# A change to a kernel

A Trainium2 kernel in raw Bass. Each change is traced through the code before it is run; then its result is given, and at the end why.

## The inputs

From the reference program:

~~~python
D_MODEL = 1024
BATCH = 1
SEQ = 256
DEPTH = 2
MEM_TOKENS = 256
GRID_W = 64
A_HEADS = 4
A_HEAD_DIM = D_MODEL // 8
A_WIDTH = A_HEADS * A_HEAD_DIM
A_CONV = 5
A_CHUNK = 128
B_HEADS = 8
B_HEAD_DIM = D_MODEL // 16
B_WIDTH = B_HEADS * B_HEAD_DIM
NA_ROWS = 8
NA_COLS = 16
C_HEADS = 8
C_HEAD_DIM = D_MODEL // 16
C_WIDTH = C_HEADS * 2 * C_HEAD_DIM
Q_BLOCK = 128
X_HEADS = 4
X_HEAD_DIM = D_MODEL // X_HEADS
FFN_HIDDEN = -(-8 * D_MODEL // (3 * 256)) * 256
ROPE_THETA = 10000.0
LN_EPS = 1e-5
DEEPNORM_ALPHA = (2 * DEPTH) ** 0.25
DEEPNORM_BETA = (8 * DEPTH) ** -0.25
N_EVEN = (DEPTH + 1) // 2
N_ODD = DEPTH // 2
EVEN_IN = 4 * A_WIDTH + 4 * A_HEADS + 3 * B_WIDTH
STATE_NEG = -1e30
MEM_LEN = 256
BLOCK_Q = 128
H_A = 8
DH_A = 64
DC_A = 128
H_IDX = 8
DH_IDX = 64
TOPK_MAX = 256
H_SB = 8
DH_SB = 64
C_CONV = 512
CONV_W = 3
W_A = H_A * DH_A
W_SB = H_SB * DH_SB
W_BRANCH = 512
N_BRANCH = 3
H_X = 4
DH_X = 128
D_FF = 2816
N_BUCKETS = 32
MAX_DISTANCE = 128
N_LN = 4
def setup_inputs(seed=0):
    out = dict(first_inputs(seed))
    for name, value in second_inputs(seed + 1).items():
        if name != "x":
            out[name + "_2"] = value
    return out
def setup_inputs(seed=0):
    import zlib
    import numpy as np
    out = dict(_drawn_inputs(seed))
    spreads = {}
    factors = {'even_rpb': 8.0,
     'odd_lambda': 6.864,
     'odd_subln_g': 7.336,
     'b_gate_2': 8.0,
     'kv_norm_g_2': 8.0,
     'rel_bias_2': 8.0}
    for name, (base, spread) in spreads.items():
        noise = np.random.default_rng([zlib.crc32(name.encode()), seed]).standard_normal(out[name].shape)
        drawn = base * np.exp(spread * noise) if base else spread * noise
        out[name] = __import__('jax').numpy.asarray(drawn.astype(out[name].dtype))
    for name, factor in factors.items():
        out[name] = (out[name] * factor).astype(out[name].dtype)
    return out
~~~

## The kernel

This version passes the check below. Parts that the changes do not touch are left out, as marked.

~~~python
from contextlib import ExitStack
import numpy as np
import concourse.bass as bass
from concourse import mybir
F32 = mybir.dt.float32
F32R = mybir.dt.float32r
ALU = mybir.AluOpType
ACT = mybir.ActivationFunctionType
AX = mybir.AxisListType.X
P = 128
D = 1024
KC = D // P
S = 256
TB = S // P
TILE = 2048
RAW, PARTS = 3, 3
# ... lines 17 to 72 left out
def program(nc, ctx, A, out, LAST=14):
    def sb(name, shape, dt=F32, on=None):
        return (on or ctx).enter_context(nc.sbuf_tensor(name, shape, dt))
# ... lines 76 to 80 left out
    st = ExitStack()
# ... lines 82 to 86 left out
    st = ExitStack()
    btab = sb("btab", [8, 512], F32, st)
    st.close()
    st = ExitStack()
    gs = sb("gs", [P, 8, 512], F32, st)
    st.close()
    oh = sb("oh", [P, KC, S], F32R)
    ol = sb("ol", [P, KC, S], F32R)
# ... lines 95 to 100 left out
    st = ExitStack()
# ... lines 102 to 104 left out
    prob = sb("prob", [P, 2, 512])
    probT = sb("probT", [P, 2, 512])
    logit = sb("logit", [P, 2, 512])
# ... lines 108 to 114 left out
    st = ExitStack()
# ... lines 116 to 121 left out
    st = ExitStack()
# ... lines 123 to 130 left out
    st = ExitStack()
# ... lines 132 to 138 left out
    st = ExitStack()
# ... lines 140 to 160 left out
    st = ExitStack()
    pad_a = sb("pad_a", [P, 768 + KC * S], F32, st)
    cm = sb("cm", [P, 2, 2, 4, P], F32, st)
    st.close()
    st = ExitStack()
    oc = sb("oc", [P, 1152], F32, st)
    rq = sb("rq", [P, 16, S], F32, st)
    rt = sb("rt", [P, 3, 512], F32, st)
    rs = sb("rs", [P, 2, 512], F32, st)
    dv = sb("dv", [P, TB, D], F32, st)
# ... lines 171 to 177 stand in the diff
    sb("gap_sc", [P, 1536 - 3 * W3], F32, st)
    tge = sb("tge", [P, P], F32, st)
    qaT = sb("qaT", [P, 4, S], F32, st)
    iqT = sb("iqT", [P, 4, S], F32, st)
    ikT = sb("ikT", [P, S], F32, st)
    ckn = sb("ckn", [P, TB, P], F32, st)
    ckT = sb("ckT", [P, S], F32, st)
    iw = sb("iw", [P, TB, 8], F32, st)
# ... lines 186 to 201 left out
    keys_of = (slice(0, P), slice(P, W3))
# ... lines 203 to 206 left out
    rpb_d = nc.dram_tensor("rpb_rows", [64, 8 * 7 * P], F32, kind="Internal").ap()
    row_d = nc.dram_tensor("bias_row", [8, 512], F32, kind="Internal").ap()
    bias_d = nc.dram_tensor("bias_rows", [P, 8 * 512], F32, kind="Internal").ap()
# ... lines 210 to 215 left out
    def sig(name):
        if name not in named:
            named[name] = sem(name)
        return named[name]
    weight_tiles = []
    ring = []
# ... lines 222 to 226 left out
    turn = {"acc": 0, "work": 0}
# ... lines 228 to 241 left out
    def open_gate(k):
        return gs[:, k // 2 + 4 * (k % 2), :] if k < 8 else prob[:, k % 2, :]
# ... lines 244 to 259 left out
    def part_of(n, low):
# ... lines 261 to 263 left out
        if slot == "side":
            return (oh, ol)[low][:, :, :].rearrange("p k s -> p (k s)")[:, 0:nk * w]
# ... lines 266 to 286 left out
    def _(pe):
        owed = [0]
        counted = [0]
        def mm(o, a, b, start, stop, full=None, transpose=False):
# ... lines 291 to 295 left out
            elif owed[0]:
                ins.then_inc(sig("weights_used"), owed[0])
                counted[0] += owed[0]
                owed[0] = 0
        def take(name, ring="work", frees=1):
            b = turn[ring] % 4 + (4 if ring == "work" else 0)
            turn[ring] += 1
            if given[b]:
                pe.wait_ge(bank_free[b], given[b])
            given[b] += frees
            uses[b] += 1
            assert name not in where, name
            where[name] = [b, uses[b], 0, given[b]]
            return ps[b]
        def await_read(*names):
            for name in names:
                pe.wait_ge(bank_free[where[name][0]], where[name][3])
# ... lines 313 to 340 left out
        def await_parts(n=None):
            await_halves(pe, len(halves) if n is None else n)
        def proj_T(name, pieces, nk, sh, sl, k0=0, ring="work", frees=1):
# ... lines 344 to 367 left out
        def to_T(name, src, ring="work"):
# ... lines 369 to 381 left out
        def mem_to_T(j):
            mem_no[0] += 1
            pe.wait_ge(sig("mem_loaded"), 16 * mem_no[0])
            for t in range(TB):
                for half in range(2):
                    to_T(("memT", j, t, half), (mem_x if j == 4 else mem_n)[:, t, half * 512:half * 512 + 512])
                    parts(("memT", j, t, half))
        def y_tile(j, W, half, k0, kc):
            if k0 == 0:
                for t in range(TB):
                    take(("y", j, t, half), "acc")
            return weights([W[k0 * P:min(k0 + 4, kc) * P, half * 512:half * 512 + 512]], min(4, kc - k0))
        def y_products(j, t, half, k0, kc, sh, sl, tile, ks=None, need=None):
            h, l = tile
            name = ("y", j, t, half)
            o = ps[where[name][0]]
            for k in ks or range(k0, min(k0 + 4, kc)):
                if need:
                    need(k + 1)
                tok = slice(t * P, t * P + P)
                three(o[:, :], sh[:, k, tok], sl[:, k, tok], h[:, k - k0, :], l[:, k - k0, :], k == 0, k == kc - 1,
                      name if k == kc - 1 else None)
# ... lines 404 to 408 left out
        def out_proj(j, W, kc, sh, sl, need=None, steps=None):
# ... lines 410 to 477 left out
        def enter(i, tiles):
            kind, _, layer, _ = SUB[i]
            views = []
            for t in range(TB):
                await_parts()
# ... lines 483 to 518 left out
        def cross_kv(j):
            _, blk, layer, _ = SUB[j]
            _, _, wkv, _, c = cross_of(blk, layer)
            await_parts()
            def values(half, k0):
# ... lines 524 to 539 left out
        def single_cross(j):
            _, blk, layer, _ = SUB[j]
            _, wq, wkv, wo, _ = cross_of(blk, layer)
            await_parts()
# ... lines 544 to 546 left out
            base = len(halves)
# ... lines 548 to 567 left out
            out_proj(j, wo, 4, oh, ol, need=lambda k: await_parts(base + k))
# ... lines 569 to 576 left out
        def cross(j):
            _, blk, layer, _ = SUB[j]
            _, wq, _, wo, c = cross_of(blk, layer)
# ... lines 580 to 582 left out
            await_parts()
# ... lines 584 to 587 left out
            base = len(halves)
            steps = [(half, k0) for k0 in range(0, 4 * c, 4) for half in range(2)]
            for t in range(4 + 3):
# ... lines 591 to 602 left out
                if c == 2 and t == 5:
                    await_parts(base + 2)
# ... lines 605 to 616 left out
            out_proj(j, wo, 4 * c, oh, ol, steps=steps[c - 1:], need=lambda k: await_parts(base + k // c))
        def ffn(j):
            _, blk, layer, which = SUB[j]
            wgu, wdown = ffn_weights(blk, layer, which)
            base = len(halves)
# ... lines 622 to 636 left out
            out_proj(j, wdown, HC, hh, hl, need=lambda k: await_parts(base + PAIRS + (2 if k < HC else 3)))
        def even(j):
            W = A["even_w_in"][0]
            await_parts()
# ... lines 641 to 720 left out
            for t in range(TB):
                for d in range(2):
                    await_read(("ST", d, t))
                    o = take(("num", d, t), "acc")
# ... lines 725 to 729 left out
            def score(u):
                r = slice(64 * (u % 2), 64 * (u % 2) + 64)
# ... lines 732 to 735 left out
            for t in range(TB):
                pe.wait_ge(sig("mlstm_out"), t + 1)
                to_T(("hT", t), logit[:, t, :])
                parts(("aT", t), in_bank=False)
            mlstm_parts = len(halves)
            for t in range(8 + 3):
                if 2 <= t < 10:
                    u = t - 2
                    transposed_probs(u, lambda tb, kb: prob[:, u % 2, tb * S + kb * P:tb * S + kb * P + P])
                if t >= 3:
                    u = t - 3
                    await_read(("T", unit[0] + u))
                    heads_out(("O", unit[0] + u - u % 2), u, lambda kb: bv[:, kb, u * 64:u * 64 + 64],
                              lambda kb: probT[:, u % 2, kb * S:kb * S + S], "work")
# ... lines 750 to 753 left out
                if t in (1, 3):
                    await_parts(mlstm_parts)
                    y_step(j, A["even_w_out"][0], t // 2, 0, KC, oh, ol)
            unit[0] += 8
            await_parts()
            out_proj(j, A["even_w_out"][0], KC, oh, ol, steps=[(0, 4), (1, 4)])
        def heads_out(name, u, v_of, p_of, ring="acc"):
            o = take(name, ring) if u % 2 == 0 else ps[where[name][0]]
            r = slice(64 * (u % 2), 64 * (u % 2) + 64)
# ... lines 763 to 767 left out
        def odd(j):
            W = A["odd_w_in"][0]
            wo = A["odd_w_out"][0]
            def rope_tile(u):
                proj_T(("rp", u), [W[:, u * P:u * P + P], W[:, D + u * P:D + u * P + P]], KC, xh, xl)
            def rotate(u):
# ... lines 774 to 776 left out
                o = take(("rot", u), "acc")
                mm(o[:, :], oc[:, 0:P], rs[:, u % 2, :], True, True, ("rot", u))
            def value_tile(i):
                for t in range(TB):
                    take(("dw", t, i), "acc")
                return weights([W[:, 2560 + i * S:2560 + i * S + S]], KC)
            def value_products(i, tile, ks):
                h, l = tile
                for t in range(TB):
                    o = ps[where[("dw", t, i)][0]]
                    tok = slice(t * P, t * P + P)
                    for k in ks:
                        three(o[:, 0:S], xh[:, k, tok], xl[:, k, tok], h[:, k, :], l[:, k, :], k == 0, k == KC - 1,
                              ("dw", t, i) if k == KC - 1 else None)
# ... lines 791 to 804 stand in the diff
                       ("OT", u) if tb == 1 else None, transpose=True)
                parts(("OT", u))
            def second_half(k):
                await_parts(base + k + 1)
                for half in range(2):
                    for t in range(TB):
                        y_products(j, t, half, 4, KC, oh, ol, held[half], [k])
            base = len(halves)
            rope_tile(0)
            rope_tile(1)
# ... lines 815 to 827 stand in the diff
                    pe.wait_ge(sig("rope_done"), t + 1)
                    for c in range(2):
                        r = slice(64 * c, 64 * c + 64)
                        o = take(("S", unit[0] + t, c))
                        for tb in range(TB):
                            mm(o[:, tb * S:tb * S + S], rq[r, t, tb * P:tb * P + P], rq[r, 8 + t, :], True, True,
# ... lines 834 to 866 stand in the diff
        def merge(j):
            _, _, l_, _ = SUB[j]
            W = A["w_mix_in_2"][l_]
            for n in range(2):
                proj_T(("iq", l_, n), [W[:, 640 + n * S:640 + n * S + S]], KC, xh, xl)
                if n == 0:
                    o = take(("ik", l_))
                    for t in range(TB):
# ... lines 875 to 883 left out
            for u in range(8):
                r = slice(64 * (u % 2), 64 * (u % 2) + 64)
# ... lines 886 to 892 left out
            def sticks(pair):
                await_read(("qs", l_, pair // 2), ("ks", l_, pair // 2))
                for t in (2 * pair, 2 * pair + 1):
                    r = slice(64 * (t % 2), 64 * (t % 2) + 64)
# ... lines 897 to 908 left out
            for pair in range(4):
                for u in (2 * pair, 2 * pair + 1):
                    pe.wait_ge(sig("softplus_masked"), 8 * l_ + u + 1)
                    o = take(("later", l_, u))
                    sp = prob[:, u % 2, :]
# ... lines 914 to 928 left out
            for t in range(-1, 8 + 4):
                if 2 <= t < 10:
# ... lines 931 to 933 left out
                    for i in range(3):
                        mm(o[:, i * P:i * P + P], prob[:, u % 2, i * P:i * P + P], ident[:, :], True, True,
# ... lines 936 to 942 left out
                if t + 1 < 8:
                    u = t + 1
                    r = slice(64 * (u % 2), 64 * (u % 2) + 64)
                    o = take(("ql", l_, u))
                    mm(o[:, 0:S], uk[r, u // 2, :], qaT[r, u // 2, :], True, True, ("ql", l_, u))
                if 3 <= t <= 10:
                    u = t - 3
                    await_read(("T", unit[0] + u))
                    o = take(("lat", l_, u), "acc")
# ... lines 952 to 954 left out
                if t >= 4:
# ... lines 956 to 958 left out
                    o = take(name, "acc") if u % 2 == 0 else ps[where[name][0]]
# ... lines 960 to 966 left out
            base = len(halves)
            for n in range(4):
                for pos, i in enumerate(BRANCHES):
                    if 3 * n + pos >= 8:
                        gate_tile(l_, 3 * n + pos)
                    if n == 0:
                        await_parts(base if i == 0 else stick_parts)
                    proj_T(("branch", l_, n, i), [A["w_branch_2"][l_, i][:, n * S:n * S + S]], 4, yh, yl, k0=4 * i)
                parts(("merged", l_, n), in_bank=False)
            wo = A["w_mix_out_2"][l_]
            await_parts(base + 2)
            y_step(j, wo, 0, 0, KC, oh, ol)
            y_step(j, wo, 1, 0, KC, oh, ol)
            await_parts()
            out_proj(j, wo, KC, oh, ol, steps=[(0, 4), (1, 4)])
        unit = [0]
# ... lines 983 to 996 left out
    def _(act):
# ... lines 998 to 1000 left out
        unit = [0]
        def split_to(n):
            while tile[0] <= min(n, len(weight_tiles) - 1):
# ... lines 1004 to 1008 left out
                act.activation(part_of(t, 0), raw_tile(t), ACT.Copy).then_inc(sig("w_high"), 1)
                tile[0] += 1
        def ahead(name, look=PARTS - 1):
            split_to(ring_tile(where[name][2] + look))
        def get(name, look=PARTS - 1):
            b, n, _, _ = where[name]
            ahead(name, look)
            act.wait_ge(bank_full[b], n)
            return ps[b]
        def await_read(name):
            act.wait_ge(bank_free[where[name][0]], where[name][3])
        def free(name, ins):
            ins.then_inc(bank_free[where[name][0]], 1)
        def link(ins):
            step[0] += 1
            ins.then_inc(sig("act_step"), 1)
            act.wait_ge(sig("act_step"), step[0])
        def high(name, dst, src):
            assert halves[name] == high_no[0], name
            high_no[0] += 1
            act.activation(dst, src, ACT.Copy).then_inc(sig("part_high"), 1)
        def wait(name, n):
            act.wait_ge(sig(name), n)
        def quad(ap):
            return ap.rearrange("p (c s) -> p c s", c=4)
        def two(ap):
            return ap.rearrange("p (c s) -> p c s", c=2)
# ... lines 1036 to 1040 left out
        def norm(j):
            for t in range(TB):
# ... lines 1043 to 1047 left out
                act.activation(mv[:, t, 2:3], mv[:, t, 1:2], ACT.Sqrt).then_inc(sig("std_ready"), 1)
# ... lines 1049 to 1064 left out
        def exps(g, src, dst, k0=0):
            for tb in range(TB):
                ins = act.activation(dst[:, tb * S:tb * S + S], src[:, tb * S:tb * S + S], ACT.Exp,
                                     bias=nmax[:, g % 2, k0 + tb:k0 + tb + 1],
                                     accum_out=psum_e[:, g % 2, k0 + tb:k0 + tb + 1])
            return ins
        def probs_T(g):
            name = ("T", g)
            o = get(name)
            free(name, act.activation(probT[:, g % 2, :], o[:, :], ACT.Copy))
        def softmax(n_units, biased, after, beside=None):
            for t in range(n_units + 3):
# ... lines 1077 to 1080 left out
                if t < n_units:
                    g = unit[0] + t
                    if biased:
                        split_to(ring_tile(where[("S", g)][2] + PARTS - 1))
                        src = logit[:, g % 2, :]
                    else:
                        src = get(("S", g))
                    wait("neg_max", g + 1)
# ... lines 1089 to 1098 left out
        def single_cross(j):
# ... lines 1100 to 1104 left out
            for u in range(4):
                g = unit[0] + u
                src = get(("S", g))
                wait("neg_max", g + 1)
                free(("S", g), exps(g, src, (prob, logit)[u // 2][:, u % 2, :]))
# ... lines 1110 to 1120 left out
        def cross(j):
            c = cross_of(SUB[j][1], 0)[4]
            base = unit[0]
# ... lines 1124 to 1126 left out
            def query(n):
                name = ("xq", j, n)
                o = get(name)
                free(name, act.activation(xq[:, 2 * n:2 * n + 2, :], two(o[:, :]), ACT.Copy,
                                          scale=float((c * P) ** -0.5)))
# ... lines 1132 to 1142 left out
        def ffn(j):
# ... lines 1144 to 1148 left out
            for q in range(PAIRS + 2):
# ... lines 1150 to 1155 left out
                elif q == PAIRS + 1:
# ... lines 1157 to 1161 left out
                if 0 < q <= PAIRS:
                    ahead(("up", j, q - 1))
                    await_read(("up", j, q - 1))
                    high(("hid", j, q - 1), hh[:, 2 * q + 1:2 * q + 3, :], two(hid[:, (q - 1) % 2, :]))
                elif q:
                    ahead(("last", j))
# ... lines 1168 to 1170 left out
        def even(j):
            for n in range(4):
# ... lines 1173 to 1175 left out
                free(("aqk", n),
                       act.activation(cpad[:, 2 * n:2 * n + 2, 2:2 + S], two(o[:, :]), ACT.Copy))
            wait("abs_f", 1)
            link(act.activation(lf[:, 1, :, :], lf[:, 0, :, :], ACT.Exp, scale=-1.0))
            act.activation(lf[:, 2, :, :], lf[:, 1, :, :], ACT.Ln, bias=1.0).then_inc(sig("softplus_f"), 1)
            o = get("tab")
            free("tab", act.activation(btab[:, :], o[0:8, :], ACT.Copy))
            for n in range(2):
                o = get(("ao", n))
                free(("ao", n), act.activation(ao[:, 2 * n:2 * n + 2, :], two(o[:, :]), ACT.Sigmoid))
            def query(n):
                o = get(("bq", n))
                free(("bq", n), act.activation(bq[:, 2 * n:2 * n + 2, :], two(o[:, :]), ACT.Copy, scale=0.125))
            def key(n):
                o = get(("bk", n))
                free(("bk", n), act.activation(bk[:, 2 * n:2 * n + 2, :], two(o[:, :]), ACT.Copy))
            query(0)
            key(0)
            ahead("cum")
# ... lines 1195 to 1197 left out
            act.activation(mm_[:, 7, :, :, :], mm_[:, 7, :, :, :], ACT.Exp).then_inc(sig("mlstm_small"), 1)
            act.activation(mm_[:, 5, :, :, :], mm_[:, 5, :, :, :], ACT.Exp, scale=-1.0).then_inc(sig("mlstm_small"), 1)
            act.activation(mm_[:, 6, :, :, :], mm_[:, 6, :, :, :], ACT.Exp).then_inc(sig("mlstm_small"), 1)
            for t in range(TB):
                for d in range(2):
                    for hd in range(4):
                        ins = act.activation(cm[:, d, t, hd, :], cm[:, d, t, hd, :], ACT.Exp,
                                             bias=mm_[:, 4, d, t, hd:hd + 1])
                    ins.then_inc(sig("decay_ready"), 1)
            query(1)
            for d in range(2):
                for half in range(2):
                    name = ("KV", d, half)
                    o = get(name)
                    free(name,
                           act.activation(cn[:, d, 2 * half:2 * half + 2, :],
                                          o[:, 0:260].rearrange("p (h e) -> p h e", h=2), ACT.Copy))
            for t in range(TB):
                for d in range(2):
                    name = ("ST", d, t)
                    o = get(name)
                    free(name, act.activation(smT[:, d, t, :, :], quad(o[:, :]), ACT.Copy))
            key(1)
            for t in range(TB):
                await_read(("hT", t))
                wait("row_stored", 16)
                high(("aT", t), oh[:, 0:4, t * P:t * P + P], quad(probT[:, t, :]))
            base = unit[0]
            def after(u):
                if u % 2:
                    name = ("O", base + u - 1)
                    o = get(name)
                    high(name, oh[:, 4 + u // 2, :], o[:, 0:S])
            softmax(8, True, after)
            out_proj(j)
        def odd(j):
            ahead(("rp", 0))
            wait("lam_sums", 1)
            act.activation(lam[:, 2:4], lam[:, 0:2], ACT.Exp).then_inc(sig("lam_exp"), 1)
            def rope_tile(u):
                o = get(("rp", u))
                if u >= 2:
# ... lines 1240 to 1264 stand in the diff
                o = get(name)
# ... lines 1266 to 1294 stand in the diff
        def gate_tile(l_, k):
            n, i = k // 3, BRANCHES[k % 3]
            name = ("bgate", l_, n, i)
            o = get(name)
            if k >= 10:
                await_read(("branch", l_, (k - 2) // 3, BRANCHES[(k - 2) % 3]))
            for m in range(2):
                r = ROWS["b_gate_2"] + (l_ * 3 + i) * 8 + 2 * n + m
                ins = act.activation(open_gate(k)[:, m * S:m * S + S], o[:, m * S:m * S + S],
                                     ACT.Sigmoid if k >= 8 else ACT.Identity, bias=pc[:, r:r + 1])
# ... lines 1305 to 1309 left out
        def conv_tile(l_, i):
            n = i // 3
            if i % 3 == 0:
# ... lines 1313 to 1315 left out
                free(("cc", l_, n), act.activation(bm[:, 1, :], o[:, :], ACT.Copy))
            elif i % 3 == 2:
                get(("cb", l_, n))
                await_read(("cb", l_, n))
                high(("yc", l_, n), yh[:, 8 + 2 * n:10 + 2 * n, :], two(bm[:, 1, :]))
# ... lines 1321 to 1323 left out
        def merge(j):
            l_ = SUB[j][2]
            ahead(("ckv", l_, 1))
            wait("ckv_var", l_ + 1)
            act.activation(cks[:, 2:4], cks[:, 0:2], ACT.Sqrt).then_inc(sig("ckv_std"), 1)
            for n in range(2):
                o = get(("iq", l_, n))
                free(("iq", l_, n),
                       act.activation(iqT[:, 2 * n:2 * n + 2, :], two(o[:, :]), ACT.Copy))
                if n == 0:
                    o = get(("ik", l_))
                    free(("ik", l_), act.activation(ikT[:, :], o[:, 0:S], ACT.Copy))
            for u in range(8):
# ... lines 1337 to 1339 left out
                free(("dot", l_, u), act.activation(prob[:, u % 2, 0:W3], o[:, 0:W3], ACT.Relu))
            def heads(what, n):
# ... lines 1342 to 1344 left out
                free(name, act.activation(dst[:, 2 * n:2 * n + 2, :], two(o[:, :]), ACT.Copy,
                                          scale=1.0 if what == "ks" else 0.125))
            def log1p(pair):
                for u in (0, 1):
                    o = get(("z", l_, 2 * pair + u))
                    ins = act.activation(logit[:, u, 0:W3], o[:, 0:W3], ACT.Abs)
                link(ins)
                link(act.activation(logit[:, :, 0:W3], logit[:, :, 0:W3], ACT.Exp, scale=-1.0))
                act.activation(logit[:, :, 0:W3], logit[:, :, 0:W3], ACT.Ln, bias=1.0)\
# ... lines 1354 to 1358 left out
            act.add_instruction(mybir.InstLoadActFuncSet(name=nc.get_next_instruction_name(), act_func_set_id=6))
# ... lines 1360 to 1362 left out
            for pair in range(4):
                ahead(("later", l_, 2 * pair + 1))
                await_read(("later", l_, 2 * pair))
                await_read(("later", l_, 2 * pair + 1))
                act.activation(probT[:, :, 0:W3], logit[:, :, 0:W3], ACT.Exp).then_inc(sig("stick_probs"), 1)
# ... lines 1368 to 1375 left out
            for t in range(-1, 8 + 4):
                if 2 <= t < 10:
                    g = unit[0] + t - 2
                    o = get(("T", g))
                    free(("T", g), act.activation(probT[:, g % 2, 0:W3], o[:, 0:W3], ACT.Copy))
                if 0 <= t < 8:
                    g = unit[0] + t
                    ahead(("S", g))
                    wait("neg_max", g + 1)
                    for tb in range(TB):
                        ins = act.activation(prob[:, g % 2, keys_of[tb]], logit[:, g % 2, keys_of[tb]], ACT.Exp,
                                             bias=nmax[:, g % 2, tb:tb + 1], accum_out=psum_e[:, g % 2, tb:tb + 1])
# ... lines 1388 to 1416 left out
    def _(dve):
# ... lines 1418 to 1420 left out
        unit = [0]
# ... lines 1422 to 1433 left out
        def ahead(name, look=PARTS - 1):
            split_to(ring_tile(where[name][2] + look))
        def get(name, look=PARTS - 1):
            b, n, _, _ = where[name]
            ahead(name, look)
            dve.wait_ge(bank_full[b], n)
            return ps[b]
        def free(name, ins):
            ins.then_inc(bank_free[where[name][0]], 1)
        def await_read(name):
            dve.wait_ge(bank_free[where[name][0]], where[name][3])
        def wait(name, n):
            dve.wait_ge(sig(name), n)
        def link(ins):
            step[0] += 1
            ins.then_inc(sig("dve_step"), 1)
            dve.wait_ge(sig("dve_step"), step[0])
        def low(name, dst, src, hi, from_bank=True):
# ... lines 1452 to 1464 left out
        def two(ap):
            return ap.rearrange("p (c s) -> p c s", c=2)
        def along(v, n):
            return v.unsqueeze(2).broadcast_to([P, v.shape[1], n])
# ... lines 1469 to 1542 left out
        def neg_max(g, biased):
            o = get(("S", g))
            if biased:
                dve.wait_ge(sig("bias_ready"), biased_no[0] + 1)
                if g >= 2:
                    wait("neg_max", g - 1)
                free(("S", g), dve.tensor_tensor(logit[:, g % 2, :], o[:, :], bias_of(g), ALU.add))
# ... lines 1550 to 1552 left out
            dve.tensor_reduce(nmax[:, g % 2, 0:2], two(o[:, :] if not biased else o), AX, ALU.max, negate=True)\
               .then_inc(sig("neg_max"), 1)
# ... lines 1555 to 1587 left out
        def cross(j):
            c = cross_of(SUB[j][1], 0)[4]
            base = unit[0]
# ... lines 1591 to 1598 left out
            split_to(ring_tile(where[("S", base)][2] + PARTS - 1))
# ... lines 1600 to 1634 left out
        def even(j):
# ... lines 1636 to 1709 left out
            for d in range(2):
                name = ("kN", d)
                o = get(name)
                free(name, dve.tensor_tensor(pk[:, d, :, :], quad(o[:, :]), along(mm_[:, 7, d, d, :], P), ALU.mult))
# ... lines 1714 to 1723 left out
            for d in range(2):
                t2 = 1 - d
                for half in range(2):
                    name = ("int", d, half)
                    o = get(name)
                    h2 = slice(2 * half, 2 * half + 2)
                    free(name, dve.tensor_tensor(cn[:, d, h2, :], o[:, 0:260].rearrange("p (h e) -> p h e", h=2),
                                                 along(mm_[:, 6, d, t2, h2], 130), ALU.mult))
# ... lines 1732 to 1736 left out
            link(dve.reciprocal(mm_[:, 9, :, :, :], mm_[:, 9, :, :, :]))
            for t in range(TB):
                for d in range(2):
                    name = ("num", d, t)
                    o = get(name)
                    h_d = quad(prob[:, d, :])
                    rd = along(mm_[:, 9, d, t, :], P)
# ... lines 1744 to 1750 left out
                dve.tensor_tensor(logit[:, t, :], prob[:, 0, :], prob[:, 1, :], ALU.add)\
# ... lines 1752 to 1758 left out
            for t in range(TB):
                low(("aT", t), ol[:, 0:4, t * P:t * P + P], quad(probT[:, t, :]), oh[:, 0:4, t * P:t * P + P], False)
            base = unit[0]
            def after(u):
                if u % 2:
                    name = ("O", base + u - 1)
                    o = get(name)
                    low(name, ol[:, 4 + u // 2, :], o[:, 0:S], oh[:, 4 + u // 2, :])
            softmax(8, True, after)
            out_proj(j)
        def odd(j):
            ahead(("rp", 0))
# ... lines 1771 to 1774 left out
            dve.tensor_reduce(lam[:, 0:2], rt[:, 0, 0:128].rearrange("p (a e) -> p a e", a=2), AX, ALU.add)\
               .then_inc(sig("lam_sums"), 1)
            wait("lam_exp", 1)
            link(dve.tensor_tensor(lam[:, 4:5], lam[:, 3:4], lam[:, 2:3], ALU.subtract))
            link(dve.tensor_scalar(lam[:, 5:6], lam[:, 4:5], -LAM_INIT, None, ALU.add))
            dve.memset(lam[:, 7:8], EPS).then_inc(sig("lam_ready"), 1)
            dve.tensor_scalar(lam[:, 6:7], pc[:, ROWS["odd_subln_g"]:ROWS["odd_subln_g"] + 1],
                              1.0 - LAM_INIT, None, ALU.mult).then_inc(sig("lam_ready"), 1)
            cos, sin = oc[:, 128:640], oc[:, 640:1152]
            def rope(u):
                name = ("rot", u)
                ahead(("rp", u))
                o = get(name)
                if u == 0:
                    wait("odd_loaded", 16)
                else:
                    wait("rope_done", u)
                free(name, dve.tensor_tensor(rt[:, 0, :], o[:, :], sin, ALU.mult))
                link(dve.tensor_tensor(rt[:, 1, :], rs[:, u % 2, :], cos, ALU.mult))
# ... lines 1794 to 1812 stand in the diff
                free(name, dve.scalar_tensor_tensor(ol[:, u, :], o[:, 0:S], lam[:, 6:7], oh[:, u, :].bitcast(F32),
# ... lines 1814 to 1820 stand in the diff
                        o = get(("S", g, c))
                        ins = dve.tensor_reduce(nmax[:, g % 2, 2 * c:2 * c + 2], two(o[:, :]), AX, ALU.max,
                                                negate=True)
# ... lines 1824 to 1831 stand in the diff
                    await_read(("S", g, 0))
                    await_read(("S", g, 1))
                    link(dve.reciprocal(rden[:, g % 2, :], psum_e[:, g % 2, :]))
                    link(dve.tensor_scalar(rden[:, g % 2, 2:4], rden[:, g % 2, 2:4], lam[:, 5:6], None, ALU.mult))
                    for tb in range(TB):
                        sl = slice(tb * S, tb * S + S)
                        ins = dve.tensor_scalar(buf[:, 0, sl], buf[:, 0, sl], rden[:, g % 2, tb:tb + 1], None, ALU.mult)
                    link(ins)
                    for tb in range(TB):
                        sl = slice(tb * S, tb * S + S)
# ... lines 1842 to 1854 stand in the diff
            n = i // 3
            y = two(bm[:, 1, :])
            if i % 3 == 0:
                ahead(("cc", l_, n))
            elif i % 3 == 1:
                name = ("ch", l_, n)
                o = get(name)
                wait("zc_pads", l_ + 1)
                await_read(("cc", l_, n))
                free(name, dve.tensor_tensor(zc[:, :, 2:2 + S], y, two(o[:, :]), ALU.mult))
# ... lines 1865 to 1875 left out
            else:
# ... lines 1877 to 1879 left out
                k = slice(8 + 2 * n, 10 + 2 * n)
                low(("yc", l_, n), yl[:, k, :], y, yh[:, k, :], False)
        def filler(l_, i):
# ... lines 1883 to 1885 left out
            else:
                ahead(("bgate", l_, number // 3, BRANCHES[number % 3]))
        def merge(j):
# ... lines 1889 to 1905 left out
            link(dve.reciprocal(cks[:, 0:2], cks[:, 2:4]))
# ... lines 1907 to 1914 left out
            for u in range(8):
                split_to(ring_tile(where[("dot", l_, u)][2] + PARTS - 1))
                await_read(("dot", l_, u))
                for tb in range(TB):
                    w = P * (tb + 1)
                    before = sc_[:, keys_of[tb]] if u == 0 else score[:, tb, 0:w]
                    ins = dve.scalar_tensor_tensor(score[:, tb, 0:w], prob[:, u % 2, keys_of[tb]],
# ... lines 1922 to 1935 left out
            def softplus(pair):
                for u in (2 * pair, 2 * pair + 1):
# ... lines 1938 to 1940 left out
                    dve.scalar_tensor_tensor(prob[:, u % 2, 0:W3], o[:, 0:W3], 0.0, logit[:, u % 2, 0:W3],
                                             ALU.max, ALU.add).then_inc(sig("softplus_ready"), 1)
                for u in (2 * pair, 2 * pair + 1):
# ... lines 1944 to 1946 left out
                    free(name, dve.tensor_tensor(logit[:, u % 2, 0:W3], o[:, 0:W3], sc_[:, 2 * W3:3 * W3], ALU.add))
# ... lines 1948 to 1963 left out
            for t in range(-1, 8 + 4):
# ... lines 1965 to 1973 left out
                if 0 <= t < 8:
# ... lines 1975 to 1978 left out
                    if g >= 2:
                        wait("neg_max", g - 1)
                    free(("S", g), dve.tensor_tensor(logit[:, g % 2, 0:W3], o[:, 0:W3], bm[:, g % 2, 0:W3], ALU.add))
# ... lines 1982 to 1985 left out
                    ins.then_inc(sig("neg_max"), 1)
# ... lines 1987 to 2033 left out
    def _(pool):
        step = [0]
        unit = [0]
        biased = [0]
        mems = [0]
        def await_read(name):
            pool.wait_ge(bank_free[where[name][0]], where[name][3])
        def link(ins):
            step[0] += 1
            ins.then_inc(sig("pool_step"), 1)
            pool.wait_ge(sig("pool_step"), step[0])
# ... lines 2045 to 2053 left out
        def mem_load(j):
            if not cross_after(j) or j >= LAST:
                return
            if SUB[j][0] == "odd":
                pool.wait_ge(bank_full[where[("dw", 1, 1)][0]], where[("dw", 1, 1)][1])
# ... lines 2059 to 2066 left out
        def even(j):
            def load(u):
                for r in range(4):
                    src = bass.AP(tensor=rpb_d.tensor, offset=(u * 7 + 3 - r) * P + 63,
# ... lines 2071 to 2124 left out
        def merge(j):
# ... lines 2126 to 2135 left out
            def load(u):
                src = bass.AP(tensor=bias_d.tensor, offset=u * 512 + 127, ap=[[8 * 512 - 1, P], [1, 384]])
                pool.dma_start(gth[:, u % 2, :], src).then_inc(sig(f"distance_loaded{u % 2}"), 16)
# ... lines 2139 to 2211 left out
~~~

## The check

Each version is built for the chip and then run in the instruction-level simulator with its race detector on. The run must end, and the outputs must be finite and agree with the reference within bounds. A version can fail by a data race, a semaphore race, a deadlock, NaN or inf, wrong values, a read of memory that it has not written, or a refusal by the build. The simulator fills memory that was never written with NaN and refuses most reads of bytes that still belong to an earlier tile.

## Change 1, to the kernel above

~~~diff
--- before.py
+++ after.py
@@ -171,7 +171,8 @@
     lamt = sb("lamt", [P, 4, 64], F32, st)
     lam = sb("lam", [P, 8], F32, st)
     on = sb("on", [P, 8, TB, P], F32, st)
-    oss = sb("oss", [P, 2, 8 * TB], F32, st)
+    osq = sb("osq", [P, 8, TB, P], F32, st)
+    oss = sb("oss", [P, 3, 8 * TB], F32, st)
     st.close()
     st = ExitStack()
     sc_ = sb("sc_", [P, 3 * W3], F32, st)
@@ -791,14 +792,14 @@
             def head_out(u, ring):
                 await_read(("T", unit[0] + u))
                 await_read(*[("dv", t, 0) if u < 4 else ("dw", t, u // 2 - 2) for t in range(TB)])
-                o = take(("O", unit[0] + u), ring)
+                o = take(("O", unit[0] + u), ring, frees=2)
                 for tb in range(TB):
                     for kb in range(TB):
                         mm(o[:, tb * P:tb * P + P], probT[:, u % 2, kb * S + tb * P:kb * S + tb * P + P],
                            dv[:, kb, u * P:u * P + P], kb == 0, kb == 1,
                            ("O", unit[0] + u) if tb == 1 and kb == 1 else None)
             def normed_to_T(u):
-                await_read(("O", unit[0] + u))
+                pe.wait_ge(sig("diff_normed"), u + 1)
                 o = take(("OT", u))
                 for tb in range(TB):
                     mm(o[:, tb * P:tb * P + P], on[:, u, tb, :], ident[:, :], True, True,
@@ -815,13 +816,12 @@
             rotate(0)
             rope_tile(2)
             rotate(1)
+            values = {}
             for t in range(8 + 2):
                 if t >= 2:
                     u = t - 2
                     buf = (prob, logit)[u % 2]
                     transposed_probs(u, lambda tb, kb: buf[:, 0, tb * S + kb * P:tb * S + kb * P + P])
-                if t >= 5:
-                    normed_to_T(t - 5)
                 if t + 2 < 8:
                     rotate(t + 2)
                 if t < 8:
@@ -834,33 +834,31 @@
                                ("S", unit[0] + t, c) if tb == 1 else None)
                 if t + 3 < 8:
                     rope_tile(t + 3)
-                elif t == 5:
-                    value_products(0, value_tile(0), range(KC))
-                    owed[0] += 1
-                elif t == 6:
-                    last_values = value_tile(1)
-                    value_products(1, last_values, range(4))
-                elif t == 7:
-                    value_products(1, last_values, range(4, KC))
-                    owed[0] += 1
-                else:
-                    half = t - 8
-                    tile = y_tile(j, wo, half, 0, KC)
-                    for tb in range(TB):
-                        y_products(j, tb, half, 0, KC, oh, ol, tile, need=lambda k: await_parts(base + k))
+                elif t in (5, 7):
+                    values[t // 2 - 2] = value_tile(t // 2 - 2)
+                    value_products(t // 2 - 2, values[t // 2 - 2], range(4))
+                elif t in (6, 8):
+                    value_products(t // 2 - 3, values[t // 2 - 3], range(4, KC))
                     owed[0] += 1
                 if t >= 3:
-                    head_out(t - 3, "acc" if t < 8 else "work")
+                    head_out(t - 3, "acc" if t < 9 else "work")
+                if t == 8:
+                    for u in range(4):
+                        normed_to_T(u)
+            def first_half(half):
+                tile = y_tile(j, wo, half, 0, KC)
+                for t in range(TB):
+                    y_products(j, t, half, 0, KC, oh, ol, tile, need=lambda k: await_parts(base + k))
+                owed[0] += 1
+            first_half(0)
             head_out(7, "work")
-            normed_to_T(5)
+            first_half(1)
+            for u in range(4, 8):
+                normed_to_T(u)
+            mem_to_T(j + 1)
             held = [y_tile(j, wo, half, 4, KC) for half in range(2)]
-            second_half(4)
-            normed_to_T(6)
-            second_half(5)
-            normed_to_T(7)
-            mem_to_T(j + 1)
-            second_half(6)
-            second_half(7)
+            for k in range(4, KC):
+                second_half(k)
             owed[0] += 2
             unit[0] += 8
             cross_kv(j + 1)
@@ -1240,25 +1238,22 @@
                     wait("rope_done", u - 1)
                 free(("rp", u), act.activation(rs[:, u % 2, :], o[:, :], ACT.Copy))
             def squares(u):
-                o = get(("O", unit[0] + u))
-                if u == 0:
-                    wait("lam_ready", 2)
+                name = ("O", unit[0] + u)
+                o = get(name)
                 for tb in range(TB):
-                    ins = act.activation(on[:, u, tb, :], o[:, tb * P:tb * P + P], ACT.Square,
+                    ins = act.activation(osq[:, u, tb, :], o[:, tb * P:tb * P + P], ACT.Square,
                                          accum_out=oss[:, 0, 2 * u + tb:2 * u + tb + 1])
-                link(ins)
-                v = slice(2 * u, 2 * u + 2)
-                link(act.activation(oss[:, 1, v], oss[:, 0, v], ACT.Ln, scale=1.0 / P, bias=lam[:, 7:8]))
-                act.activation(oss[:, 0, v], oss[:, 1, v], ACT.Exp, scale=-0.5).then_inc(sig("diff_roots"), 1)
+                free(name, ins)
+            def deviations(u0, u1):
+                await_read(("O", unit[0] + u1 - 1))
+                v = slice(2 * u0, 2 * u1)
+                act.activation(oss[:, 1, v], oss[:, 0, v], ACT.Sqrt, scale=1.0 / P, bias=lam[:, 7:8])                   .then_inc(sig("diff_std"), 1)
             def normed(u):
                 name = ("OT", u)
                 o = get(name)
-                if u == 0:
-                    wait("lam_ready", 2)
                 assert halves[name] == high_no[0], name
                 high_no[0] += 1
                 act.activation(oh[:, u, :], o[:, 0:S], ACT.Copy, scale=lam[:, 6:7]).then_inc(sig("part_high"), 1)
-            act.add_instruction(mybir.InstLoadActFuncSet(name=nc.get_next_instruction_name(), act_func_set_id=6))
             get(("dv", 1, 0))
             for t in range(TB):
                 name = ("dv", t, 0)
@@ -1266,29 +1261,40 @@
                 free(name, act.activation(dv[:, t, 0:512], o[:, :], ACT.Copy))
             for u in range(3):
                 rope_tile(u)
-            for t in range(8 + 2):
-                if t in (6, 8):
-                    i = t // 2 - 3
-                    for tb in range(TB):
-                        name = ("dw", tb, i)
-                        o = get(name)
-                        free(name, act.activation(dv[:, tb, 512 + i * S:512 + i * S + S], o[:, 0:S], ACT.Copy))
+            def late_values(i):
+                for tb in range(TB):
+                    name = ("dw", tb, i)
+                    o = get(name)
+                    free(name, act.activation(dv[:, tb, 512 + i * S:512 + i * S + S], o[:, 0:S], ACT.Copy))
+            for t in range(8):
                 if t >= 2:
                     probs_T(unit[0] + t - 2)
-                if t >= 5:
-                    normed(t - 5)
-                if t < 8:
-                    g = unit[0] + t
-                    for c in range(2):
-                        src = get(("S", g, c))
-                        wait("neg_max", g + 1)
-                        free(("S", g, c), exps(g, src, (prob, logit)[t % 2][:, c, :], k0=2 * c))
+                if t == 7:
+                    late_values(0)
+                g = unit[0] + t
+                for c in range(2):
+                    src = get(("S", g, c))
+                    wait("neg_max", g + 1)
+                    free(("S", g, c), exps(g, src, (prob, logit)[t % 2][:, c, :], k0=2 * c))
                 if t + 3 < 8:
                     rope_tile(t + 3)
-                if t >= 3:
+                if 3 <= t < 7:
                     squares(t - 3)
-            squares(7)
-            for u in range(5, 8):
+            wait("lam_ready", 2)
+            deviations(0, 4)
+            squares(4)
+            deviations(4, 5)
+            probs_T(unit[0] + 6)
+            late_values(1)
+            squares(5)
+            deviations(5, 6)
+            for u in range(4):
+                normed(u)
+            probs_T(unit[0] + 7)
+            for u in (6, 7):
+                squares(u)
+                deviations(u, u + 1)
+            for u in range(4, 8):
                 normed(u)
             unit[0] += 8
             out_proj(j)
@@ -1794,19 +1800,20 @@
                 await_read(name)
                 dve.tensor_tensor(rq[:, u:16:8, :], two(rt[:, 0, :]), two(rt[:, 1, :]), ALU.add)\
                    .then_inc(sig("rope_done"), 1)
-            def normed_head(u):
+            def taken(u):
                 name = ("O", unit[0] + u)
                 o = get(name)
-                wait("diff_roots", u + 1)
-                v = slice(2 * u, 2 * u + 2)
-                ins = dve.tensor_tensor(on[:, u, :, :], two(o[:, 0:2 * P]), along(oss[:, 0, v], P), ALU.mult)
-                free(name, ins)
-                await_read(name)
+                free(name, dve.tensor_copy(on[:, u, :, :], two(o[:, 0:2 * P])))
+            def normed_heads(u0, u1):
+                await_read(("O", unit[0] + u1 - 1))
+                wait("diff_std", 1 if u0 == 0 else u0 - 2)
+                v = slice(2 * u0, 2 * u1)
+                link(dve.reciprocal(oss[:, 2, v], oss[:, 1, v]))
+                for u in range(u0, u1):
+                    dve.tensor_tensor(on[:, u, :, :], on[:, u, :, :], along(oss[:, 2, 2 * u:2 * u + 2], P), ALU.mult)                       .then_inc(sig("diff_normed"), 1)
             def normed(u):
                 name = ("OT", u)
                 o = get(name)
-                if u == 0:
-                    wait("lam_ready", 2)
                 assert halves[name] == low_no[0], name
                 low_no[0] += 1
                 wait("part_high", low_no[0])
@@ -1814,7 +1821,7 @@
                                                     ALU.mult, ALU.subtract))
             rope(0)
             rope(1)
-            for t in range(8 + 2):
+            for t in range(8 + 1):
                 if t < 8:
                     g = unit[0] + t
                     for c in range(2):
@@ -1824,8 +1831,6 @@
                     ins.then_inc(sig("neg_max"), 1)
                 if t + 2 < 8:
                     rope(t + 2)
-                if t >= 5:
-                    normed(t - 5)
                 if 1 <= t <= 8:
                     g = unit[0] + t - 1
                     buf = (prob, logit)[(t - 1) % 2]
@@ -1842,13 +1847,20 @@
                         ins = dve.scalar_tensor_tensor(buf[:, 0, sl], buf[:, 1, sl], rden[:, g % 2, 2 + tb:3 + tb],
                                                        buf[:, 0, sl], ALU.mult, ALU.add)
                     ins.then_inc(sig("prob_ready"), 1)
-                if t >= 4:
-                    normed_head(t - 4)
-            normed_head(6)
-            normed(5)
-            normed_head(7)
-            normed(6)
-            normed(7)
+                if 4 <= t < 8:
+                    taken(t - 4)
+            taken(4)
+            normed_heads(0, 4)
+            taken(5)
+            for u in (4, 5):
+                normed_heads(u, u + 1)
+            for u in range(4):
+                normed(u)
+            for u in (6, 7):
+                taken(u)
+                normed_heads(u, u + 1)
+            for u in range(4, 8):
+                normed(u)
             unit[0] += 8
             out_proj(j)
         def conv_tile(l_, i):
~~~

### Trace

1. Diff in order.
 - SBUF: adds `osq` [P,8,2,128] (8192 bytes per partition); `oss` gains a third row.
 - PE `head_out`: O tiles get `frees=2`; `normed_to_T` waits `diff_normed` in place of `bank_free`.
 - PE loop: normed transposes move to t == 8; value tiles run over t = 5 to 8; O0 to O5 go in "acc", O6 and O7 in "work"; `first_half` follows the loop; `mem_to_T` moves before the held tiles.
 - ACT: squares go to `osq`; `deviations` uses Sqrt and increments `diff_std`; the set-6 load goes; the loop shrinks to 8 trips with an explicit tail.
 - DVE: `taken` copies O to `on`; `normed_heads` scales it and increments `diff_normed`; the `lam_ready` wait goes.

2. Space. The printed odd scope was 4608+16384+6144+4096+8192+1024+32+8192+128 = 48800 bytes and becomes 57056. It is an overlay closed before the merge scope opens. The other overlays and the base are left out, so no total can be formed. Whether another phase's live tile, such as `mem_x`, shares the added bytes also lies in omitted lines.

3. Producers of the new bytes. `osq[:, u, tb, :]` is only written. `oss[:, 0, ...]` comes from the `accum_out` of both squares. `deviations(u0, u1)` first does `await_read(("O", unit[0] + u1 - 1))`, a wait on a total that includes the squares' increment; earlier squares precede it on ACT's FIFO. Row 1 is written by Sqrt and awaited through `diff_std`. Row 2 is written by the linked reciprocal before the multiply. The result 1/sqrt(sum/P + eps) equals the old exp(-0.5 ln(...)).

4. `diff_std` counts. ACT calls are (0,4), (4,5), (5,6), (6,7), (7,8), giving 1 to 5. DVE's `1 if u0 == 0 else u0 - 2` asks 1, then 2, 3, 4, 5 for u0 = 4 to 7. `diff_normed` reaches u + 1 in head order, and PE waits u + 1. Each semaphore has one incrementing engine, so no foreign increment can meet these waits.

5. Does `frees=2` break `bank_free`? `take` does `given[b] += frees`, and both `squares` and `taken` free once. Every wait asks the whole total to date, which needs both engines in either order, and the next tenant starts only after that total. There is no semaphore race.

6. "acc" ring by hand: rot5, O0, rot6, O1, rot7, dw00, dw10, O2, O3, dw01, dw11, O4, O5, y00, y10, y01, y11. Each waits for the tile four earlier.
 - dw00 needs O0: squares(0) at ACT trip 3, taken(0) at DVE trip 4, which needs S4 and rot6, both issued on PE by t=4.
 - O2 needs O1: taken(1) at DVE trip 5 needs S5 and rot7, issued before O2.
 - dw01 at t=7 needs dw00: `late_values(0)` at ACT trip 7 follows probs_T(5), whose T5 is issued earlier in PE t=7.
 - O5 needs O3: squares(3) at trip 6, taken(3) at DVE trip 7.
 - y00 needs dw01 from `late_values(1)`.
 - y01 and y11 need O4 and O5, both freed before normed(0).
 No cycle appears.

7. "work" ring, taking transposes there: T5, S7a, S7b, T6, OT0, OT1, OT2, OT3, T7, O6, O7, OT4. OT3 waits T6, read by probs_T(6) after deviations(4,5), which needs only O4. OT0 to OT3 also need `diff_normed` 4, hence taken(4) and `diff_std` 1; O4 was issued at t=7. T7 waits OT0, freed by DVE normed(0), which follows normed_heads(5,6) and `diff_std` 3; that needs O5, issued before OT0. O6 waits OT1 and needs `late_values(1)`, done before squares(5). `head_out(7)` needs probs_T(7), after ACT normed(0..3). OT6 and OT7 need squares and taken of 6 and 7, whose O tiles precede them. Acyclic.

8. Weight parts, PARTS = 3: v0, v1, y0, y1, h0, h1. v0 is released after t=6 and v1 after t=8; y0 and y1 after each `first_half`. h0 can reuse v1's place and h1 y0's, both released before OT4 ends. `held` therefore does not wait for itself on the printed releases.

9. Half order. PE makes OT0 to OT3, OT4 to OT7, then memT. ACT and DVE normed follow 0..3, 4..7, then `out_proj(j)`; the asserts on `high_no` and `low_no` hold. `first_half` needs base+1 to base+4, `second_half(k)` base+k+1. memT still follows OT7, as before.

10. Removed waits. `probT[u % 2]` is rewritten by probs_T(u) after head_out(u-2): probs_T(5) follows squares(3), probs_T(6) follows squares(4), probs_T(7) follows squares(5), each having waited on that O bank. `exps` into `buf` still follows probs_T(t-2). DVE's lost `lam_ready` wait concerns `lam[:, 6:7]`, its own write, followed by many linked rope instructions. ACT waits `lam_ready` 2 before its first use of `lam[:, 7:8]`, and all its `normed` calls come later.

11. Read-modify of `on`: `taken` writes; `normed_heads` awaits the last O's total, which includes DVE's own copy; the multiply is in place, elementwise, on equal shapes. PE reads only after `diff_normed`. Closed.

12. Activation sets. Sqrt replaces Ln; the Trainium skill says a compiler pass puts a load before every activation that needs one, so dropping the manual load costs time only.

13. PSUM reads. `squares(u)` (ACT) and `taken(u)` (DVE) both wait only `bank_full` of O(u), then read one bank. Does anything order them? DVE trip u+4 depends on ACT through exps(u+3) and, for u = 0 and 1, rope_tile(u+6), both before squares(u). Nothing does. The Trainium skill's PSUM page says that reads by two engines of one bank × quadrant collide on silicon. The check's detector must count two reads as a conflict for this to fail; the values cannot differ by order of reading. `take` and `proj_T` already carry a `frees` count, needed where two engines release one bank, though its users are left out. This remains an open risk.

14. Weighing: counts, rings, halves, parts and removed waits close. The riskiest new access is `taken`'s copy beside `squares`; against writers it is closed by `frees=2` and the `take` wait, while read against read stays unordered. The second risk is osq's overlay in omitted lines. A pass is forecast, with a data-race report on the shared bank as the main alternative.

Verdict before the run: it passes the check (chance of passing: 64 in 100).

### Result

The version failed with a data race.

~~~text
PsumBankConflict: PSUM bank conflict (core 0): DVE READ(bank3) and the earlier Activation READ(bank3) both use PSUM bank 3, partitions 0-31, and nothing orders them: the earlier instruction is Activation instruction #257 and engine DVE is only synchronized with Activation instructions through #255.
Prior Instruction I-18277 : ACT Activation out=[dt.float32@osq_set+128:[[2048, 128], [1, 128]], dt.float32@oss_set+1:[[48, 128], [1, 1]]] in=[dt.float32@bank3_set+128:[[512, 128], [1, 128]], 0, 1, 0] func=ActivationFunctionType.Square  update:S[bank_free3]++1
Current Instruction I-21354 : DVE TensorCopy wait:S[bank_full3]>=9 out=[dt.float32@on_set:[[2048, 128], [1, 256]]] in=[dt.float32@bank3_set:[[512, 128], [1, 256]]]  update:S[bank_free3]++1
~~~

## Trying a fix

Step 13 found it: I-18277 is `squares(0)` at `tb` 1 (Activation #257); I-21354 is `taken(0)`, DVE synchronized only through #255. Both read bank 3. The repair needs `taken` to wait for ACT's free: total minus one, since DVE's own is outstanding.

~~~diff
--- before.py
+++ after.py
@@ -1804,4 +1804,5 @@
                 name = ("O", unit[0] + u)
                 o = get(name)
+                dve.wait_ge(bank_free[where[name][0]], where[name][3] - 1)
                 free(name, dve.tensor_copy(on[:, u, :, :], two(o[:, 0:2 * P])))
             def normed_heads(u0, u1):
~~~

Every earlier tenant's free is in the total, so the wait can pass only after `squares(u)`, and DVE's uncounted free follows its own wait. All eight heads are covered. Deadlock is the new risk: `squares(u)` precedes the `deviations` call that needs `taken(u)`, and the earlier ACT waits need only earlier DVE work, so no cycle appears. `get` splits weights before the wait. No space is added; a hidden overlay conflict of `osq` remains possible. Chance of passing: 85 in 100.

The patched version passed the check.

The pass confirms the missing order and the wait, and bears out that no deadlock or overlay fault was hidden; the patched version was not run on a chip. It cures the fault: the program now reads each O bank with one engine at a time. The change keeps its separate squares, grouped roots and two frees per tile, and gives up only the overlap of the two reads. The printed code shows no other place to mend: in the OT tiles DVE's `normed` already waits `part_high`.

## Why change 1 failed

The rule is in the Trainium skill's PSUM page: two engines may not be in one bank and quadrant at once, reads against reads included. Before the change, `normed_head` waited `diff_roots`, raised after the linked squares. A chip would be harmed whenever the reads overlap: that page reports `PSUM_COLLISION` and mostly wrong data for colliding readers. This kernel on a chip: not run.

The trace in hindsight. Step 13 reached the exact pair and found that "Nothing does" order it, then left it as "an open risk" on whether the detector "must count two reads as a conflict". The page it cited says that such reads collide, so the step should have closed as the failure.

Its remark that "the values cannot differ by order of reading" is true of order but misses the hazard, which is overlap. The precedent drawn from an existing `frees` argument showed nothing about simultaneous reads.

The removed lines showed the old protection: `normed_head` had `wait("diff_roots", u + 1)` before its bank read. Step 10 reviewed removed waits but did not visit this one, so step 14's statement that the removed waits close is false. Step 5's count is right, yet in this version neither of the bank's two readers waits for it before reading, so it leaves their reads unordered. The patched version uses that same count, less DVE's own free, to order the two readers. The sum in step 2, the counts in step 4 and the ring order in step 6 hold.

To carry over. When a change lets two engines access one PSUM bank in the same quadrant, two reads included, look for waits, direct or through another engine, that order the two accesses. A doubled free count orders only what waits on it, such as the bank's next tenant.
